# A change to a kernel

A Trainium2 kernel in raw Bass. Each change is traced through the code before it is run; then its result is given, and at the end why.

## The inputs

From the reference program:

~~~python
D_MODEL = 1024
BATCH = 1
SEQ = 256
DEPTH = 2
N_A_LAYERS = DEPTH // 2
N_B_LAYERS = DEPTH - N_A_LAYERS
CONV_WIDTH = 3
FFN_HIDDEN = -(-8 * D_MODEL // (3 * 256)) * 256
N_HEADS = 16
N_KV_GROUPS = 4
HEADS_PER_GROUP = N_HEADS // N_KV_GROUPS
HEAD_DIM = 64
L_CMP = 32
D_CMP = 16
L_SLC = 64
N_SEL = 16
WINDOW = 512
CMP_HIDDEN = 256
Q_BLOCK = 64
N_KV_SETS = 6
RMS_EPS = 1e-5
NEG_INF = -1e30
FORCE_BONUS = 1e4
DEPTH_2 = 1
ATTN_WIDTH = D_MODEL // 2
ATTN_HEAD_DIM = 64
N_ATTN_HEADS = ATTN_WIDTH // ATTN_HEAD_DIM
MLSTM_WIDTH = D_MODEL - ATTN_WIDTH
N_MLSTM_HEADS = 4
MLSTM_HEAD_DIM = MLSTM_WIDTH // N_MLSTM_HEADS
MLSTM_CHUNK = 64
CONV_WIDTH_2 = 4
DILATED_PATTERNS = ((128, 1), (512, 4), (2048, 16))
ATTN_BLOCK = 128
ATTN_SCALE = ATTN_HEAD_DIM ** -0.5
D_FF = ((8 * D_MODEL // 3 + 255) // 256) * 256
N_MOD = 6
RMS_EPS_2 = 1e-6
IN_COLS = sum(IN_SPLITS)
_drawn_inputs = setup_inputs
def setup_inputs(seed=0):
    out = dict(first_inputs(seed))
    for name, value in second_inputs(seed + 1).items():
        if name != "x":
            out[name + "_2"] = value
    return out
def setup_inputs(seed=0):
    import zlib
    import numpy as np
    out = dict(_drawn_inputs(seed))
    spreads = {}
    factors = {'kv_norm': 7.14,
     'cmp_pe_k': 8.0,
     'cmp_pe_v': 8.0,
     'b_norm': 8.0,
     'f_norm': 2.959,
     'g_mix_2': 4.337,
     'b_conv_2': 64.0,
     'b_igate_2': 200.0,
     'q_norm_g_2': 8.0,
     'k_norm_g_2': 8.0,
     'mlstm_norm_g_2': 19.65,
     'g_ffn_2': 4.078}
    for name, (base, spread) in spreads.items():
        noise = np.random.default_rng([zlib.crc32(name.encode()), seed]).standard_normal(out[name].shape)
        drawn = base * np.exp(spread * noise) if base else spread * noise
        out[name] = __import__('jax').numpy.asarray(drawn.astype(out[name].dtype))
    for name, factor in factors.items():
        out[name] = (out[name] * factor).astype(out[name].dtype)
    return out
~~~

## The kernel

This version passes the check below. Parts that the changes do not touch are left out, as marked.

~~~python
from contextlib import ExitStack
import concourse.bass as bass
from concourse import mybir
F32 = mybir.dt.float32
F32R = mybir.dt.float32r
ALU = mybir.AluOpType
ACT = mybir.ActivationFunctionType
AX_X = mybir.AxisListType.X
P = 128
T = 256
TT = T // P
D = 1024
KT = D // P
FFN = 2816
FT = FFN // P
NH, NG = 16, 4
HD = 64
NH2 = 8
NM = 4
NEG = -1e30
SLOPES = [2.0 ** (-8.0 * (h + 1) / NH) for h in range(NH)]
# ... lines 22 to 33 left out
KV = F0 + FT
QG = KV + 6
WO = QG + 4
F1 = WO + 4
MX = F1 + FT
MO = MX + 14
F2 = MO + 4
GTOTAL = F2 + FT
FFNS = (F0, F1, F2)
MX_QA, MX_KA, MX_VA, MX_QM, MX_KM, MX_VM, MX_OG = (MX + 2 * n for n in range(7))
def plan_chunks():
    chunks, chunk_of = [], {}
    def steps(first, n, pair):
        for g in range(first, first + n, 2):
            chunk_of[g] = chunk_of[g + 1] = len(chunks)
            chunks.append(("pair" if pair else "flat", g))
    steps(CV, 8, True)
    steps(BG, 4, False)
# ... lines 52 to 60 stand in the diff
    steps(MO, 4, False)
    steps(F2, FT, True)
    return chunks, chunk_of
CHUNKS, CHUNK_OF = plan_chunks()
def layer_kernel(nc, t, out, last_stage=7):
    ctx = ExitStack()
    def sb(name, shape, dt=F32, on=ctx):
        return on.enter_context(nc.sbuf_tensor(name, shape, dt))
    def sem(name):
        return ctx.enter_context(nc.semaphore(name))
# ... lines 71 to 74 left out
    opa_hi = sb("opa_hi", [P, KT, T], F32R)
    opa_lo = sb("opa_lo", [P, KT, T], F32R)
    ybuf = sb("ybuf", [P, KT, T])
    silu_g = sb("silu_g", [P, 2, T])
# ... lines 79 to 82 left out
    ident = sb("ident", [P, P])
    ones = sb("ones", [P, P])
    ones64 = sb("ones64", [P, P])
    eps = sb("eps", [P, 2])
# ... lines 87 to 92 left out
    qg_hi = sb("qg_hi", [P, KT, 48], F32R)
    qg_lo = sb("qg_lo", [P, KT, 48], F32R)
# ... lines 95 to 101 stand in the diff
    fac = sb("fac", [P, 3, 4])
# ... lines 103 to 107 left out
    lstm_mask = sb("lstm_mask", [P, 384])
    sel4 = sb("sel4", [NM, NM, P])
    small = sb("small", [P, 64])
    cfac = sb("cfac", [P, 2, TT, 8])
    over = ExitStack()
# ... lines 113 to 115 left out
    over = ExitStack()
    qk_a = sb("qk_a", [P, KT, T], on=over)
    v_a = sb("v_a", [P, TT, 512], on=over)
# ... lines 119 to 129 stand in the diff
    opb_lo = sb("opb_lo", [P, KT, T], F32R, on=over_b)
    d_raw = sb("d_raw", [P, 2, 2, D], on=over_b)
# ... lines 132 to 134 left out
    over_b = ExitStack()
    e_buf = sb("e_buf", [P, 3, 768], on=over_b)
    pt_buf = sb("pt_buf", [P, 2, 384], on=over_b)
# ... lines 138 to 147 left out
    w2_v = sb("w2_v", [P, 2, HD], on=over_b)
    over_b.close()
# ... lines 150 to 164 stand in the diff
    prow = sb("prow", [P, 2, P], on=over_b)
    over_b.close()
    sb("over_b_extent", [P, 12288])
    ps = ctx.enter_context(nc.psum_tensor("ps", [P, 8, 512], F32))
    x_loaded, par_loaded, side_loaded = sem("x_loaded"), sem("par_loaded"), sem("side_loaded")
# ... lines 170 to 178 left out
    g_done, g_evac = sem("g_done"), sem("g_evac")
    d_done = sem("d_done")
    opa_hi_made, opa_made = sem("opa_hi_made"), sem("opa_made")
# ... lines 182 to 191 left out
                                                     sem("hid_hi_made"), sem("hid_lo_made"))
# ... lines 193 to 199 stand in the diff
    scored, shifted, exp_made, scaled = sem("scored"), sem("shifted"), sem("exp_made"), sem("scaled")
    pt_done, pt_slc, pt_win, pv_done = sem("pt_done"), sem("pt_slc"), sem("pt_win"), sem("pv_done")
# ... lines 202 to 211 stand in the diff
                                                      sem("abs_made"), sem("num_made"))
# ... lines 213 to 219 stand in the diff
    def halves(ap):
        return ap.rearrange("p k (two n) -> p k two n", two=2)
# ... lines 222 to 228 stand in the diff
        return tile[:, :, :].rearrange("p k t -> p (k t)").rearrange("p (a d) -> p a d", a=TT)
    def w1_view(slot):
        return g_raw[:, slot, :, :].rearrange("p k n -> p (k n)").rearrange("p (l n) -> p l n", l=16)
    def par_col(name, i=0, n=1):
        return par[:, ROWS[name] + i:ROWS[name] + i + n]
# ... lines 234 to 242 left out
    def mod_col(i):
# ... lines 244 to 249 stand in the diff
    cmax = small[:, 16:48]
    q_gain = small[:, 8:9]
# ... lines 252 to 384 left out
        for a, lo, w in ((1, 0, 256), (0, 256, 128)):
# ... lines 386 to 408 left out
        for lo, w in ((0, 256), (256, 128)):
# ... lines 410 to 459 left out
    def _(act):
        def split_g(g):
            if g >= glimit:
                return
            c = CHUNK_OF[g]
            act.wait_ge(g_loaded[c % 2], 32 * (c // 2 + 1))
            if g >= 2:
                act.wait_ge(g_done, g - 1)
            paired = CHUNKS[c][0] == "pair"
            act.activation(part_view(g_hi, g, paired), raw_step(g), ACT.Copy).then_inc(g_hi_made, 1)
# ... lines 470 to 535 left out
        for name in ("q_norm_g_2", "k_norm_g_2"):
            r0 = ROWS[name] - P
            for lo in (0, HD):
# ... lines 539 to 546 stand in the diff
        act.wait_ge(side_loaded, 64)
        act.activation(qg_hi[:, :, :], qg_raw[:, :, :], ACT.Copy).then_inc(side_hi, 1)
        act.activation(if_hi[:, :, :], if_raw[:, :, :], ACT.Copy).then_inc(side_hi, 1)
# ... lines 550 to 566 left out
        if last_stage >= 3:
            norm_root(2, [(opa_hi, opa_hi_made, Y_BASE[2], None), (opb_hi, opb_hi_made, Y_BASE[2] + 8, None)])
            for s in range(6):
                act.wait_ge(g_done, KV + s + 1)
                tiles = pair(gbank(KV + s))
                if s < 2:
# ... lines 573 to 575 left out
                    act.activation(x[HD:P, :, 0, 0:T - 1], tiles[0:HD, :, 1:T], ACT.Copy).then_inc(kv_copied, 1)
                elif s in (2, 4):
                    k = k_dup[:, (s - 2) // 2, :, :].rearrange("p (t two) n -> p t two n", two=2)
# ... lines 579 to 584 stand in the diff
            act.wait_ge(cmp_hid_done, 2)
            for a in range(2):
# ... lines 587 to 618 stand in the diff
        if last_stage >= 4:
            ffn(1)
        if last_stage >= 5:
            norm_root(4, [])
            norm_root(5, [(opa_hi, opa_hi_made, Y_BASE[5], 0)])
            for s in range(14):
                g = MX + s
                act.wait_ge(g_done, g + 1)
                if MX_QM <= g < MX_VM:
                    n = g - MX_QM
                    if n >= 1:
# ... lines 630 to 687 stand in the diff
            for s in range(4):
                act.wait_ge(g_done, MO + s + 1)
# ... lines 690 to 693 left out
    def _(dve):
        links = [0]
        def own(ins):
            links[0] += 1
            ins.then_inc(dve_own, 1)
            dve.wait_ge(dve_own, links[0])
        def split_g(g):
            if g >= glimit:
                return
            paired = CHUNKS[CHUNK_OF[g]][0] == "pair"
            dve.wait_ge(g_hi_made, g + 1)
            dve.tensor_tensor(part_view(g_lo, g, paired), raw_step(g), part_view(g_hi, g, paired).bitcast(F32),
                              ALU.subtract).then_inc(g_lo_made, 1)
# ... lines 707 to 728 left out
        def fill_a(fill, gain, bias=None):
# ... lines 730 to 780 left out
        def evac(ins, g):
            ins.then_inc(g_evac, 1)
            dve.wait_ge(g_evac, evacs(g))
# ... lines 784 to 791 left out
        for n, (hi, lo, raw) in enumerate(((qg_hi, qg_lo, qg_raw), (if_hi, if_lo, if_raw))):
# ... lines 793 to 822 left out
        if last_stage >= 3:
# ... lines 824 to 827 left out
            def cmp_blocks(w):
                pe = par_col("cmp_pe_v" if w else "cmp_pe_k", 0, 16)
                for q in range(2):
                    x = x_cmp[:, w, :, 16 * q:16 * q + 256].rearrange("p g (n l two) -> p l g n two", l=8, two=2)
                    e = pe[:, 8 * q:8 * q + 8].unsqueeze(2).unsqueeze(3).to_broadcast([P, 8, NG, 16])
                    dve.tensor_tensor(b_cmp[:, 8 * q:8 * q + 8, :, :], x[:, :, :, :, 0], e, ALU.add).then_inc(b_cmp_made, 1)
            for s in range(6):
# ... lines 835 to 844 left out
                elif s in (2, 4):
                    k = k_dup[:, (s - 2) // 2, :, :].rearrange("p (t two) n -> p t two n", two=2)
                    dve.tensor_copy(k[0:HD, :, 1, :], tiles[HD:P])
                    dve.wait_ge(kv_copied, 2 + s // 2)
# ... lines 849 to 864 stand in the diff
# ... lines 865 to 867 left out
            dve.tensor_tensor(vc_blk[:, :, :], v, blk16.unsqueeze(2).to_broadcast([P, 8, HD]),
                              ALU.mult).then_inc(kc_made, 1)
# ... lines 870 to 881 left out
            for b in range(2):
                last = dve.tensor_tensor(cfac[:, b, :, :], c[:, b, :, :], gate0[:, b, :, :], ALU.mult)
            own(last)
            own(dve.tensor_tensor(cfac[:, :, :, :], cfac[:, :, :, :],
# ... lines 886 to 895 stand in the diff
                    own(dve.reciprocal(fac[:, p % 3, :], zsum[:, p % 3, :]))
                    g2 = gates[:, :, 3 * p + 1:3 * p + 3]
# ... lines 898 to 904 left out
                if h < NH:
                    dve.wait_ge(scored, h + 1)
                    dve.wait_ge(bias_made, h + 1)
                    for a, b, lo, w in ((1, 0, 0, 256), (1, 1, 256, 256), (0, 0, 512, 128), (0, 1, 640, 128)):
                        i = 2 * a + b
                        src = ps[:, 2 * (h % 2) + (1 - a), b * w:(b + 1) * w]
                        bias = bias_h[:, h % 2, 0:256] if a else bias_h[:, h % 2, 256:384]
# ... lines 912 to 922 stand in the diff
        if last_stage >= 5:
# ... lines 924 to 933 left out
            for s in range(14):
# ... lines 935 to 942 left out
                elif g < MX_VM:
                    n = g - MX_QM
                    dve.wait_ge(z_copied, n + 1)
                    for a in range(2):
# ... lines 947 to 954 left out
                        for w in (1, 2, 3):
# ... lines 956 to 958 left out
                            if w < 3:
                                own(ins)
                    ins.then_inc(conv_made, 1)
# ... lines 962 to 1001 stand in the diff
# ... lines 1002 to 1011 left out
                if h < NH2:
                    dve.wait_ge(scored, NH + h + 1)
                    dve.wait_ge(consts, c_dil)
                    for a, lo, w in ((1, 0, 256), (0, 256, 128)):
                        last = dve.tensor_tensor_reduce(e_dil[:, h % 3, lo:lo + w], ps[:, h % 2, lo:lo + w],
# ... lines 1017 to 1045 stand in the diff
                dve.tensor_tensor(x, x, og_s[:, m, :], ALU.mult).then_inc(mix_made, 1)
                dve.wait_ge(opa_hi_made, 8 * A_FILL["mix"] + 5 + m)
                dve.tensor_tensor(opa_lo[:, 4 + m, :], x, opa_hi[:, 4 + m, :].bitcast(F32),
                                  ALU.subtract).then_inc(opa_made, 1)
# ... lines 1050 to 1066 left out
    def _(pe):
        def g_step(g, hi, lo, ready, tokens_out=False, slots=None, bank=None, waited=False):
# ... lines 1069 to 1086 left out
            mm.then_inc(g_done, 1)
        def g_free(g):
            for f, first in enumerate(FFNS):
# ... lines 1090 to 1095 stand in the diff
        def filled(signal, before, per=1):
# ... lines 1097 to 1162 left out
        if last_stage >= 3:
# ... lines 1164 to 1170 stand in the diff
                for a in range(2):
                    for l in range(16):
                        mm = pe.matmul(ps[:, w, a * 64:(a + 1) * 64], w1_view(c % 2)[:, l, a * P:(a + 1) * P],
                                       b_cmp[:, l, :, :].rearrange("p g n -> p (g n)"), start=(l == 0), stop=(l == 15))
# ... lines 1175 to 1187 stand in the diff
                pe.matmul(ps[:, 2, 0:64], w2_k[:, a, :, :].rearrange("p w n -> p (w n)"),
# ... lines 1189 to 1208 left out
            def scores(h):
# ... lines 1210 to 1212 left out
                for a, w in ((1, 256), (0, 128)):
                    for b in range(2):
                        mm = pe.matmul(ps[:, 2 * (h % 2) + (1 - a), b * w:(b + 1) * w],
                                       q_t[lo:lo + HD, h // 2, a * P:(a + 1) * P], k_dup[lo:lo + HD, b, g, 0:w],
# ... lines 1217 to 1222 stand in the diff
                pe.wait_ge(scaled, h + 1)
                if h >= 1:
                    pe.wait_ge(pt_slc, h)
                    pe.wait_ge(pt_win, h)
# ... lines 1227 to 1251 left out
        if last_stage >= 5:
# ... lines 1253 to 1260 left out
            for s in range(14):
# ... lines 1262 to 1293 stand in the diff
                lo, j = HD * (h % 2), h // 2
# ... lines 1295 to 1300 left out
            for h in range(NH2):
# ... lines 1302 to 1317 left out
                pe.matmul(o[:, P:T], v_a[:, 1, h * HD:(h + 1) * HD], pt_dil[:, h % 2, 256:384], start=False, stop=True,
                          skip_group_check=True).then_inc(pv_done, 1)
            pe.wait_ge(shifted, NH + NH2)
# ... lines 1321 to 1352 stand in the diff
            ffn(2, 6, "n6")
# ... lines 1354 to 1377 left out
~~~

## The check

Each version is built for the chip and then run in the instruction-level simulator with its race detector on. The run must end, and the outputs must be finite and agree with the reference within bounds. A version can fail by a data race, a semaphore race, a deadlock, NaN or inf, wrong values, a read of memory that it has not written, or a refusal by the build. The simulator fills memory that was never written with NaN and refuses most reads of bytes that still belong to an earlier tile. The race detector takes semaphore waits and drains, with what follows from them, as order. Queue order serves between TensorE's matmuls and transposes, except in the row-tile case below; on another engine it does not order a compute instruction's write after an earlier compute instruction's read, whatever the distance. It also counts as data races, when nothing orders them, two engines on one PSUM bank and 32-partition quadrant, reads included; two matmuls from different row tiles of one tiling mode into one bank and quadrant; and two Pool instructions in which different Q7 cores both read or both write the same 16 partitions, the cores being counted from each operand's start partition. A wait on an engine's compute instruction covers its earlier compute instructions. Most reads of SBUF or PSUM bytes last written under another tensor's name are refused, padding included.

## Change 1, to the kernel above

~~~diff
--- before.py
+++ after.py
@@ -52,9 +52,9 @@
     steps(AO, 4, False)
     steps(F0, FT, True)
     steps(KV, 6, False)
+    steps(QG, 4, False)
     chunks.append(("cmp", 0))
     chunks.append(("cmp", 1))
-    steps(QG, 4, False)
     steps(WO, 4, False)
     steps(F1, FT, True)
     steps(MX, 14, False)
@@ -95,7 +95,7 @@
     if_raw = sb("if_raw", [P, KT, 8])
     if_hi = sb("if_hi", [P, KT, 8], F32R)
     if_lo = sb("if_lo", [P, KT, 8], F32R)
-    if_bias = sb("if_bias", [P, 8])
+    if_bias = sb("if_bias", [NM, 2])
     gates = sb("gates", [P, TT, 48])
     nmax = sb("nmax", [P, 3, 4])
     zsum = sb("zsum", [P, 3, 4])
@@ -119,11 +119,9 @@
     qk_m = sb("qk_m", [P, KT, T], on=over)
     v_m = sb("v_m", [P, TT, 512], on=over)
     og_s = sb("og_s", [P, NM, T], on=over)
-    if_tok = sb("if_tok", [P, TT, 8], on=over)
-    if_tmp = sb("if_tmp", [P, TT, 3, 4], on=over)
     a_col = sb("a_col", [P, TT, NM], on=over)
     comb = sb("comb", [16, 2, T], on=over)
-    sb("pad_a", [P, 8192 - 7168 - 16 - 24 - 8 - 512], on=over)
+    sb("pad_a", [P, 8192 - 7168 - 8 - 512], on=over)
     ctx.push(over)
     over_b = ExitStack()
     opb_hi = sb("opb_hi", [P, KT, T], F32R, on=over_b)
@@ -150,15 +148,12 @@
     over_b = ExitStack()
     e_dil = sb("e_dil", [P, 3, 384], on=over_b)
     pt_dil = sb("pt_dil", [P, 2, 384], on=over_b)
-    qk_rt = sb("qk_rt", [P, 2, T], on=over_b)
     rows = sb("rows", [NM, 7, T], on=over_b)
     ones_row = sb("ones_row", [NM, T], on=over_b)
-    decay = sb("decay", [P, 2, 384], on=over_b)
-    s_lstm = sb("s_lstm", [P, 2, 384], on=over_b)
-    l_abs = sb("l_abs", [P, 2, T], on=over_b)
-    l_emt = sb("l_emt", [P, 2, T], on=over_b)
-    l_num = sb("l_num", [P, 2, T], on=over_b)
-    l_sq = sb("l_sq", [P, 2, T], on=over_b)
+    decay = sb("decay", [P, NM, 384], on=over_b)
+    l_abs = sb("l_abs", [P, NM, T], on=over_b)
+    l_emt = sb("l_emt", [P, NM, T], on=over_b)
+    l_sq = sb("l_sq", [P, NM, T], on=over_b)
     mix = sb("mix", [P, KT, T], on=over_b)
     over_b.close()
     over_b = ExitStack()
@@ -193,7 +188,8 @@
     kv_copied = sem("kv_copied")
     b_cmp_made, cmp_hid_done, cmp_hid_silu = sem("b_cmp_made"), sem("cmp_hid_done"), sem("cmp_hid_silu")
     kc_done, kc_made = sem("kc_done"), sem("kc_made")
-    gate_done, gate_exp, gates_made = sem("gate_done"), sem("gate_exp"), sem("gates_made")
+    gate_done, gate_exp, gate_turned, gates_made = (sem("gate_done"), sem("gate_exp"), sem("gate_turned"),
+                                                    sem("gates_made"))
     cs_done, cs_shift, cs_exp, cs_made = sem("cs_done"), sem("cs_shift"), sem("cs_exp"), sem("cs_made")
     pct_done, pct_made = sem("pct_done"), sem("pct_made")
     bias_made = sem("bias_made")
@@ -202,10 +198,9 @@
     comb_done = sem("comb_done")
     z_copied, conv_made = sem("z_copied"), sem("conv_made")
     qk_sq, qk_ss, qk_root, qk_made = sem("qk_sq"), sem("qk_ss"), sem("qk_root"), sem("qk_made")
-    og_exp = sem("og_exp")
-    if_done, if_in, if_abs, if_tok_made = sem("if_done"), sem("if_in"), sem("if_abs"), sem("if_tok_made")
-    rows_turned, rows_made, a_turned, a_made = (sem("rows_turned"), sem("rows_made"),
-                                                sem("a_turned"), sem("a_made"))
+    og_made = sem("og_made")
+    if_done, if_in, if_abs = sem("if_done"), sem("if_in"), sem("if_abs")
+    rows_made, a_turned, a_made = sem("rows_made"), sem("a_turned"), sem("a_made")
     m_cast, arg_made, decay_made, emt_made = (sem("m_cast"), sem("arg_made"), sem("decay_made"),
                                               sem("emt_made"))
     ls_done, ls_made, num_done, abs_made, num_made = (sem("ls_done"), sem("ls_made"), sem("num_done"),
@@ -213,7 +208,7 @@
     lsq_made, lss_done, lroot_made, mix_made = (sem("lsq_made"), sem("lss_done"), sem("lroot_made"),
                                                 sem("mix_made"))
     out_turned, out_made = sem("out_turned"), sem("out_made")
-    act_own, dve_own, pool_own = sem("act_own"), sem("dve_own"), sem("pool_own")
+    dve_own = sem("dve_own")
     conv_ready_made = sem("conv_ready_made")
     c_basic, c_block1 = 6, 6 + 21
     c_comb, c_dil = c_block1 + 3, c_block1 + 3 + 6
@@ -222,7 +217,7 @@
     def pair(bank, n=T):
         return ps[:, bank, 0:2 * n].rearrange("p (a n) -> p a n", a=2)
     def evacs(g):
-        return g + 1 - FT * sum(g >= f + FT for f in FFNS)
+        return g + 1 - FT * sum(g >= f + FT for f in FFNS) - max(0, min(2, g + 1 - MX_OG))
     def gbank(g):
         return 4 + g % 4
     def token_view(tile):
@@ -244,6 +239,7 @@
         return mod[:, i:i + 1]
     q_t = ybuf
     pct = silu_g
+    gate_row = silu_g[0:48, 0, :]
     vrep = hid
     ctmp = e_buf[:, 2, 0:2 * T]
     blk16 = small[:, 0:8]
@@ -539,8 +535,8 @@
                 act.dma_start(prow[r0:r0 + 1, 1, lo:lo + HD], t[name]).then_inc(par_loaded, 16)
         act.dma_start(qg_raw[:, :, :], by_tile(t["b_w_qg"][0])[:, :, D:D + 48]).then_inc(side_loaded, 16)
         act.dma_start(if_raw[:, :, :], by_tile(t["w_in_2"][0])[:, :, 3584:3592]).then_inc(side_loaded, 16)
-        act.dma_start(if_bias[:, 0:4], t["b_igate_2"].to_broadcast([P, 4])).then_inc(side_loaded, 16)
-        act.dma_start(if_bias[:, 4:8], t["b_fgate_2"].to_broadcast([P, 4])).then_inc(side_loaded, 16)
+        for i, name in enumerate(("b_igate_2", "b_fgate_2")):
+            act.dma_start(if_bias[:, i:i + 1], t[name].rearrange("a n -> n a")).then_inc(side_loaded, 16)
         act.wait_ge(consts, c_basic)
         split_g(0)
         split_g(1)
@@ -579,6 +575,9 @@
                     act.activation(k[0:HD, :, 0, :], tiles[0:HD], ACT.Copy)
                     act.activation(k[HD:P, :, 0, :], tiles[0:HD], ACT.Copy).then_inc(kv_copied, 1)
                 split_g(KV + s + 2)
+            for s in range(2):
+                act.wait_ge(g_done, QG + s + 1)
+                split_g(QG + s + 2)
             act.wait_ge(cmp_hid_done, 1)
             act.activation(hid_cmp[:, 0, :, :, :].rearrange("p a g n -> p (a g n)"), ps[:, 0, 0:128],
                            ACT.Silu).then_inc(cmp_hid_silu, 1)
@@ -587,32 +586,33 @@
                 src = ps[:, 1, a * 64:(a + 1) * 64].rearrange("p (g n) -> p g n", g=NG)
                 act.activation(vrep[:, a, 0:P].rearrange("p (g h n) -> p g h n", g=NG, h=2),
                                src.unsqueeze(2).to_broadcast([P, NG, 2, 16]), ACT.Silu).then_inc(cmp_hid_silu, 1)
-            for s in range(4):
-                act.wait_ge(g_done, QG + s + 1)
-                split_g(QG + s + 2)
             act.wait_ge(gate_done, 1)
-            act.activation(gates[:, :, :].rearrange("p a n -> p (a n)"), ps[:, 3, 256:352], ACT.Exp,
-                           scale=-1.0).then_inc(gate_exp, 1)
+            act.activation(gate_row[:, :], ps[0:48, 3, 0:T], ACT.Exp, scale=-1.0).then_inc(gate_exp, 1)
             act.wait_ge(cs_shift, 1)
             act.activation(ctmp, ctmp, ACT.Exp).then_inc(cs_exp, 1)
             act.wait_ge(pct_done, 1)
             act.activation(pct[:, :, :].rearrange("p a n -> p (a n)"), ps[:, 7, :], ACT.Copy).then_inc(pct_made, 1)
-            for h in range(NH + 2):
-                if h >= 2:
-                    act.wait_ge(pt_done, h - 1)
-                    act.activation(pt_buf[:, 0, :], ps[:, 4, 0:384], ACT.Copy).then_inc(pt_slc, 1)
+            for h in range(NH + 3):
+                if h >= 4 and h % 2 == 0:
+                    j = (h - 4) // 2
+                    act.wait_ge(pv_done, 2 * j + 2)
+                    act.activation(opa_hi[:, j, :], ps[:, 6 + j % 2, 0:T], ACT.Copy).then_inc(opa_hi_made, 1)
                 if h < NH:
                     act.wait_ge(shifted, h + 1)
-                    for a, b, lo, w in ((1, 0, 0, 256), (1, 1, 256, 256), (0, 0, 512, 128), (0, 1, 640, 128)):
-                        e = e_buf[:, h % 3, lo:lo + w]
-                        i = 2 * a + b
-                        last = act.activation(e, e, ACT.Exp, bias=nmax[:, h % 3, i:i + 1], scale=-1.0,
-                                              accum_out=zsum[:, h % 3, i:i + 1])
-                    last.then_inc(exp_made, 1)
-                if h >= 3 and h % 2 == 1:
-                    j = (h - 3) // 2
-                    act.wait_ge(pv_done, 2 * j + 2)
-                    act.activation(opa_hi[:, j, :], ps[:, 6 + j % 2, 0:T], ACT.Copy).then_inc(opa_hi_made, 1)
+                for a in (1, 0):
+                    if h < NH:
+                        for b in range(2):
+                            lo, w, i = (256 * b, 256, 2 + b) if a else (512 + 128 * b, 128, b)
+                            e = e_buf[:, h % 3, lo:lo + w]
+                            last = act.activation(e, e, ACT.Exp, bias=nmax[:, h % 3, i:i + 1], scale=-1.0,
+                                                  accum_out=zsum[:, h % 3, i:i + 1])
+                        if a == 0:
+                            last.then_inc(exp_made, 1)
+                    if a == 1 and 1 <= h <= NH:
+                        act.wait_ge(pt_done, h)
+                        act.activation(pt_buf[:, 0, :], ps[:, 4, 0:384], ACT.Copy).then_inc(pt_slc, 1)
+                if h in (3, 6):
+                    split_g(WO + (h - 3) // 3)
             for s in range(4):
                 act.wait_ge(g_done, WO + s + 1)
                 split_g(WO + s + 2)
@@ -630,58 +630,69 @@
                         act.wait_ge(conv_made, n)
                     act.activation(zpad[:, :, 4:T + 4], pair(gbank(g)), ACT.Copy).then_inc(z_copied, 1)
                 split_g(g + 2)
+                if s < 4:
+                    act.wait_ge(g_evac, evacs(g))
+                    act.activation(ybuf[:, 2 * s:2 * s + 2, :], qk_a[:, 2 * s:2 * s + 2, :], ACT.Square).then_inc(qk_sq, 1)
+                if s == 1:
+                    act.wait_ge(if_in, 2)
+                    act.activation(rows[:, 5, :], rows[:, 1, :], ACT.Abs).then_inc(if_abs, 1)
+                    act.wait_ge(if_abs, 1)
+                    act.activation(rows[:, 5, :], rows[:, 5, :], ACT.Exp, scale=-1.0).then_inc(if_abs, 1)
+                if s == 2:
+                    act.wait_ge(if_abs, 2)
+                    act.activation(rows[:, 5, :], rows[:, 5, :], ACT.Ln, bias=1.0).then_inc(if_abs, 1)
+                if 2 <= s < 6:
+                    j = s - 2
+                    act.wait_ge(qk_ss, j + 1)
+                    act.activation(ybuf[:, 2 * j:2 * j + 2, :], pair(j % 2), ACT.Ln, scale=1.0 / HD,
+                                   bias=eps[:, 1:2]).then_inc(qk_root, 1)
+                if s == 5:
+                    act.wait_ge(qk_root, 4)
+                    for j in range(4):
+                        y = ybuf[:, 2 * j:2 * j + 2, :]
+                        act.activation(y, y, ACT.Exp, scale=-0.5).then_inc(qk_root, 1)
                 if MX_QM <= g < MX_VM:
                     act.wait_ge(conv_made, n + 1)
                     m = qk_m[:, 2 * n:2 * n + 2, :]
                     act.activation(m, m, ACT.Silu).then_inc(conv_ready_made, 1)
                 if g >= MX_OG:
                     n = g - MX_OG
-                    act.activation(og_s[:, 2 * n:2 * n + 2, :], pair(gbank(g)), ACT.Exp, scale=-1.0).then_inc(og_exp, 1)
+                    act.activation(og_s[:, 2 * n:2 * n + 2, :], pair(gbank(g)), ACT.Sigmoid).then_inc(og_made, 1)
         if last_stage >= 6:
-            for j in range(4):
-                act.wait_ge(g_evac, evacs(MX + j))
-                act.activation(ybuf[:, 2 * j:2 * j + 2, :], qk_a[:, 2 * j:2 * j + 2, :], ACT.Square).then_inc(qk_sq, 1)
-            for j in range(4):
-                act.wait_ge(qk_ss, j + 1)
-                act.activation(ybuf[:, 2 * j:2 * j + 2, :], pair(j), ACT.Sqrt, scale=1.0 / HD,
-                               bias=eps[:, 1:2]).then_inc(qk_root, 1)
-            act.wait_ge(if_in, 1)
-            act.activation(if_tmp[:, :, 0, :], if_tok[:, :, 4:8], ACT.Abs).then_inc(act_own, 1)
-            act.wait_ge(act_own, 1)
-            act.activation(if_tmp[:, :, 1, :], if_tmp[:, :, 0, :], ACT.Exp, scale=-1.0).then_inc(act_own, 1)
-            act.wait_ge(act_own, 2)
-            act.activation(if_tmp[:, :, 2, :], if_tmp[:, :, 1, :], ACT.Ln, bias=1.0).then_inc(if_abs, 1)
-            for h in range(NH2 + 2):
-                if h >= 2:
-                    act.wait_ge(pt_done, NH + h - 1)
-                    act.activation(pt_dil[:, h % 2, :], ps[:, 4 + h % 2, 0:384], ACT.Copy).then_inc(pt_slc, 1)
+            for h in range(NH2 + 3):
+                if h >= 4 and h % 2 == 0:
+                    j = (h - 4) // 2
+                    act.wait_ge(pv_done, NH + 2 * j + 2)
+                    act.activation(opa_hi[:, j, :], ps[:, 6 + j % 2, 0:T], ACT.Copy).then_inc(opa_hi_made, 1)
                 if h < NH2:
                     act.wait_ge(shifted, NH + h + 1)
-                    for a, lo, w in ((1, 0, 256), (0, 256, 128)):
-                        e = e_dil[:, h % 3, lo:lo + w]
-                        last = act.activation(e, e, ACT.Exp, bias=nmax[:, h % 3, a:a + 1], scale=-1.0)
-                    last.then_inc(exp_made, 1)
-                if h >= 3 and h % 2 == 1:
-                    j = (h - 3) // 2
-                    act.wait_ge(pv_done, NH + 2 * j + 2)
-                    act.activation(opa_hi[:, j, :], ps[:, 6 + j % 2, 0:T], ACT.Copy).then_inc(opa_hi_made, 1)
+                    act.activation(e_dil[:, h % 3, 0:256], e_dil[:, h % 3, 0:256], ACT.Exp,
+                                   bias=nmax[:, h % 3, 1:2], scale=-1.0)
+                if 1 <= h <= NH2:
+                    act.wait_ge(pt_done, NH + h)
+                    act.activation(pt_dil[:, (h - 1) % 2, :], ps[:, 4 + (h - 1) % 2, 0:384], ACT.Copy).then_inc(pt_slc, 1)
+                if h < NH2:
+                    act.activation(e_dil[:, h % 3, 256:384], e_dil[:, h % 3, 256:384], ACT.Exp,
+                                   bias=nmax[:, h % 3, 0:1], scale=-1.0).then_inc(exp_made, 1)
             for m in range(NM):
-                b = m % 2
-                if m >= 2:
-                    act.wait_ge(num_made, m - 1)
                 act.wait_ge(arg_made, m + 1)
-                act.activation(l_emt[:, b, :], ps[:, b, T:2 * T], ACT.Exp, scale=-1.0).then_inc(emt_made, 1)
-                act.activation(decay[:, b, 0:256], decay[:, b, 0:256], ACT.Exp, bias=a_col[:, 0, m:m + 1])
-                act.activation(decay[:, b, 256:384], decay[:, b, 256:384], ACT.Exp,
+                act.activation(l_emt[:, m, :], ps[:, m, T:2 * T], ACT.Exp, scale=-1.0).then_inc(emt_made, 1)
+                act.activation(decay[:, m, 0:256], decay[:, m, 0:256], ACT.Exp, bias=a_col[:, 0, m:m + 1])
+                act.activation(decay[:, m, 256:384], decay[:, m, 256:384], ACT.Exp,
                                bias=a_col[:, 1, m:m + 1]).then_inc(decay_made, 1)
+            for m in range(NM):
                 act.wait_ge(num_done, m + 1)
-                act.activation(l_abs[:, b, :], ps[:, 4 + b, T:2 * T], ACT.Abs).then_inc(abs_made, 1)
-                act.wait_ge(num_made, m + 1)
-                act.activation(l_sq[:, b, :], mix[:, 4 + m, :], ACT.Square).then_inc(lsq_made, 1)
-            for j in range(2):
-                act.wait_ge(lss_done, 2 * j + 2)
-                act.activation(mix[:, 2 * j:2 * j + 2, :], pair(6 + j), ACT.Sqrt, scale=1.0 / P,
-                               bias=eps[:, 1:2]).then_inc(lroot_made, 1)
+                act.activation(l_abs[:, m, :], ps[:, m, T:2 * T], ACT.Abs).then_inc(abs_made, 1)
+                if m >= 1:
+                    act.wait_ge(num_made, m)
+                    act.activation(l_sq[:, m - 1, :], mix[:, 3 + m, :], ACT.Square).then_inc(lsq_made, 1)
+            act.wait_ge(num_made, NM)
+            act.activation(l_sq[:, NM - 1, :], mix[:, 3 + NM, :], ACT.Square).then_inc(lsq_made, 1)
+            act.wait_ge(lss_done, NM)
+            act.activation(mix[:, 0:4, :], ps[:, 0:4, 0:T], ACT.Ln, scale=1.0 / P, bias=eps[:, 1:2]).then_inc(lroot_made, 1)
+            act.wait_ge(lroot_made, 1)
+            for m in range(NM):
+                act.activation(mix[:, m, :], mix[:, m, :], ACT.Exp, scale=-0.5).then_inc(lroot_made, 1)
             for m in range(NM):
                 act.wait_ge(mix_made, m + 1)
                 act.activation(opa_hi[:, 4 + m, :], mix[:, 4 + m, :], ACT.Copy).then_inc(opa_hi_made, 1)
@@ -849,16 +860,17 @@
                     evac(dve.tensor_copy(k[HD:P, :, 1, :], tiles[HD:P]), g)
                 else:
                     evac(dve.tensor_copy(v_tok[:, (s - 3) // 2, :, :], tiles), g)
-                if s == 5:
-                    dve.wait_ge(cmp_hid_done, 1)
-                    cmp_blocks(1)
                 split_g(g + 2)
             for s in range(4):
                 g = QG + s
                 dve.wait_ge(g_done, g + 1)
                 evac(dve.tensor_scalar(q_t[:, 2 * s:2 * s + 2, :], pair(gbank(g)), HD ** -0.5, None, ALU.mult), g)
-                split_g(g + 2)
-            dve.wait_ge(gate_exp, 1)
+                if s < 2:
+                    split_g(g + 2)
+            dve.wait_ge(cmp_hid_done, 1)
+            cmp_blocks(1)
+            dve.wait_ge(gate_turned, 1)
+            own(dve.tensor_copy(gates[:, :, :], ps[:, 3, 256:352].rearrange("p (a n) -> p a n", a=TT)))
             own(dve.tensor_scalar(gates[:, :, :], gates[:, :, :], 1.0, None, ALU.add))
             dve.reciprocal(gates[:, :, :], gates[:, :, :]).then_inc(gates_made, 1)
             dve.wait_ge(kc_done, 1)
@@ -886,10 +898,7 @@
                                   any_vis[:, :].unsqueeze(1).unsqueeze(3).to_broadcast([P, 2, TT, 8]), ALU.mult))
             f = cfac[:, :, :, :].rearrange("p b a h -> p (b a h)")
             dve.tensor_tensor(c4(ctmp), c4(ctmp), f.unsqueeze(2).to_broadcast([P, 32, 16]), ALU.mult).then_inc(cs_made, 1)
-            for h in range(NH + 2):
-                if h >= 2:
-                    dve.wait_ge(pt_done, h - 1)
-                    dve.tensor_copy(pt_buf[:, 1, :], ps[:, 5, 0:384]).then_inc(pt_win, 1)
+            for h in range(NH + 3):
                 if 1 <= h <= NH:
                     p = h - 1
                     dve.wait_ge(exp_made, p + 1)
@@ -912,11 +921,16 @@
                         last = dve.tensor_tensor_reduce(e_buf[:, h % 3, lo:lo + w], src, bias, -1.0, 3.0e38,
                                                         ALU.add, ALU.min, nmax[:, h % 3, i:i + 1])
                     last.then_inc(shifted, 1)
-                if h >= 3 and h % 2 == 1:
-                    j = (h - 3) // 2
+                if 1 <= h <= NH:
+                    dve.wait_ge(pt_done, h)
+                    dve.tensor_copy(pt_buf[:, 1, :], ps[:, 5, 0:384]).then_inc(pt_win, 1)
+                if h >= 4 and h % 2 == 0:
+                    j = (h - 4) // 2
                     dve.wait_ge(opa_hi_made, 8 * A_FILL["attn"] + j + 1)
                     dve.tensor_tensor(opa_lo[:, j, :], ps[:, 6 + j % 2, 0:T], opa_hi[:, j, :].bitcast(F32),
                                       ALU.subtract).then_inc(opa_made, 1)
+                if h in (3, 6):
+                    split_g(WO + (h - 3) // 3)
             add_product(WO)
         if last_stage >= 4:
             ffn(1, 3, "n3", gain_of("f_norm", 8), None)
@@ -962,40 +976,35 @@
                 elif g < MX_OG:
                     n = g - MX_VM
                     evac(dve.tensor_copy(v_m[:, :, n * T:(n + 1) * T], tiles), g)
-                else:
-                    n = g - MX_OG
-                    o = og_s[:, 2 * n:2 * n + 2, :]
-                    dve.wait_ge(og_exp, n + 1)
-                    evac(dve.tensor_scalar(o, o, 1.0, None, ALU.add), g)
-                    own(dve.reciprocal(o, o))
+                if s == 1:
+                    dve.wait_ge(if_done, 1)
+                    dve.wait_ge(side_loaded, 64)
+                    for i in range(2):
+                        dve.tensor_scalar(rows[:, i, :], ps[0:NM, 2, i * T:(i + 1) * T], if_bias[:, i:i + 1], None,
+                                          ALU.add).then_inc(if_in, 1)
                 split_g(g + 2)
+                if s == 4:
+                    own(dve.memset(ones_row[:, :], 1.0))
+                    dve.wait_ge(if_abs, 3)
+                    own(dve.scalar_tensor_tensor(out=rows[:, 1, :], in0=rows[:, 1, :], scalar=0.0, in1=rows[:, 5, :],
+                                                 op0=ALU.min, op1=ALU.subtract))
+                    own(dve.tensor_tensor_scan(rows[:, 2, :], ones_row[:, :], rows[:, 1, :], 0.0, ALU.mult, ALU.add))
+                    own(dve.tensor_tensor(rows[:, 3, :], rows[:, 0, :], rows[:, 2, :], ALU.subtract))
+                    own(dve.tensor_tensor_scan(rows[:, 4, :], ones_row[:, :], rows[:, 3, :], 0.0, ALU.mult, ALU.max))
+                    dve.tensor_scalar(rows[:, 5, :], rows[:, 4, :], -1.0, None, ALU.mult)
+                    dve.tensor_tensor(rows[:, 6, :], rows[:, 2, :], rows[:, 4, :], ALU.add).then_inc(rows_made, 1)
+                if s in (10, 11):
+                    for j in (2 * s - 20, 2 * s - 19):
+                        dve.wait_ge(qk_root, 5 + j)
+                        for k in (2 * j, 2 * j + 1):
+                            ins = dve.scalar_tensor_tensor(out=qk_a[:, k, :], in0=qk_a[:, k, :],
+                                                           scalar=q_gain if k < 4 else par_col("k_norm_g_2"),
+                                                           in1=ybuf[:, k, :], op0=ALU.mult, op1=ALU.mult)
+                        ins.then_inc(qk_made, 1)
         if last_stage >= 6:
-            dve.wait_ge(if_done, 1)
-            dve.wait_ge(side_loaded, 64)
-            dve.tensor_tensor(if_tok[:, :, :], ps[:, 4, 0:16].rearrange("p (a n) -> p a n", a=TT),
-                              if_bias[:, :].unsqueeze(1).to_broadcast([P, TT, 8]), ALU.add).then_inc(if_in, 1)
-            for j in range(4):
-                dve.wait_ge(qk_root, j + 1)
-                own(dve.reciprocal(ybuf[:, 2 * j:2 * j + 2, :], ybuf[:, 2 * j:2 * j + 2, :]))
-                for k in (2 * j, 2 * j + 1):
-                    ins = dve.scalar_tensor_tensor(out=qk_a[:, k, :], in0=qk_a[:, k, :],
-                                                   scalar=q_gain if k < 4 else par_col("k_norm_g_2"),
-                                                   in1=ybuf[:, k, :], op0=ALU.mult, op1=ALU.mult)
-                ins.then_inc(qk_made, 1)
-            dve.wait_ge(if_abs, 1)
-            dve.scalar_tensor_tensor(out=if_tok[:, :, 4:8], in0=if_tok[:, :, 4:8], scalar=0.0, in1=if_tmp[:, :, 2, :],
-                                     op0=ALU.min, op1=ALU.subtract).then_inc(if_tok_made, 1)
-            dve.wait_ge(rows_turned, 1)
-            own(dve.memset(ones_row[:, :], 1.0))
-            own(dve.tensor_copy(rows[:, 0:2, :], ps[0:NM, 5, :].rearrange("p (a n) -> p a n", a=2)))
-            own(dve.tensor_tensor_scan(rows[:, 2, :], ones_row[:, :], rows[:, 1, :], 0.0, ALU.mult, ALU.add))
-            own(dve.tensor_tensor(rows[:, 3, :], rows[:, 0, :], rows[:, 2, :], ALU.subtract))
-            own(dve.tensor_tensor_scan(rows[:, 4, :], ones_row[:, :], rows[:, 3, :], 0.0, ALU.mult, ALU.max))
-            dve.tensor_scalar(rows[:, 5, :], rows[:, 4, :], -1.0, None, ALU.mult)
-            dve.tensor_tensor(rows[:, 6, :], rows[:, 2, :], rows[:, 4, :], ALU.add).then_inc(rows_made, 1)
             dve.wait_ge(a_turned, 1)
-            dve.tensor_copy(a_col[:, :, :], ps[:, 4, 16:24].rearrange("p (a n) -> p a n", a=TT)).then_inc(a_made, 1)
-            for h in range(NH2 + 2):
+            dve.tensor_copy(a_col[:, :, :], ps[:, 2, 0:8].rearrange("p (a n) -> p a n", a=TT)).then_inc(a_made, 1)
+            for h in range(NH2 + 3):
                 if 1 <= h <= NH2:
                     p = h - 1
                     dve.wait_ge(exp_made, NH + p + 1)
@@ -1017,29 +1026,32 @@
                                                         dil_mask[:, lo:lo + w], -1.0, 3.0e38, ALU.add, ALU.min,
                                                         nmax[:, h % 3, a:a + 1])
                     last.then_inc(shifted, 1)
-                if h >= 3 and h % 2 == 1:
-                    j = (h - 3) // 2
+                if h >= 4 and h % 2 == 0:
+                    j = (h - 4) // 2
                     dve.wait_ge(opa_hi_made, 8 * A_FILL["mix"] + j + 1)
                     dve.tensor_tensor(opa_lo[:, j, :], ps[:, 6 + j % 2, 0:T], opa_hi[:, j, :].bitcast(F32),
                                       ALU.subtract).then_inc(opa_made, 1)
-            for m in range(NM):
-                b = m % 2
-                dve.wait_ge(m_cast, m + 1)
-                dve.tensor_tensor(decay[:, b, 0:256], ps[:, b, 0:T], lstm_mask[:, 0:256], ALU.add)
-                dve.tensor_tensor(decay[:, b, 256:384], ps[:, b, P:T], lstm_mask[:, 256:384], ALU.add).then_inc(arg_made, 1)
+            def lstm_weights(m):
                 dve.wait_ge(ls_done, m + 1)
                 dve.wait_ge(decay_made, m + 1)
-                dve.scalar_tensor_tensor(out=s_lstm[:, b, :], in0=ps[:, 2 + b, 0:384], scalar=P ** -0.5,
-                                         in1=decay[:, b, :], op0=ALU.mult, op1=ALU.mult).then_inc(ls_made, 1)
+                dve.scalar_tensor_tensor(out=decay[:, m, :], in0=ps[:, 4 + m, 0:384], scalar=P ** -0.5,
+                                         in1=decay[:, m, :], op0=ALU.mult, op1=ALU.mult).then_inc(ls_made, 1)
+            for m in range(NM):
+                dve.wait_ge(m_cast, m + 1)
+                dve.tensor_tensor(decay[:, m, 0:256], ps[:, m, 0:T], lstm_mask[:, 0:256], ALU.add)
+                dve.tensor_tensor(decay[:, m, 256:384], ps[:, m, P:T], lstm_mask[:, 256:384], ALU.add).then_inc(arg_made, 1)
+                if m >= 1:
+                    lstm_weights(m - 1)
+            lstm_weights(NM - 1)
+            for m in range(NM):
+                d = l_abs[:, m, :]
                 dve.wait_ge(abs_made, m + 1)
                 dve.wait_ge(emt_made, m + 1)
-                own(dve.tensor_tensor(l_abs[:, b, :], l_abs[:, b, :], l_emt[:, b, :], ALU.max))
-                own(dve.reciprocal(l_abs[:, b, :], l_abs[:, b, :]))
-                dve.tensor_tensor(mix[:, 4 + m, :], ps[:, 4 + b, 0:T], l_abs[:, b, :], ALU.mult).then_inc(num_made, 1)
+                own(dve.tensor_tensor(d, d, l_emt[:, m, :], ALU.max))
+                own(dve.reciprocal(d, d))
+                dve.tensor_tensor(mix[:, 4 + m, :], ps[:, m, 0:T], d, ALU.mult).then_inc(num_made, 1)
             for m in range(NM):
-                if m % 2 == 0:
-                    dve.wait_ge(lroot_made, m // 2 + 1)
-                    own(dve.reciprocal(mix[:, m:m + 2, :], mix[:, m:m + 2, :]))
+                dve.wait_ge(lroot_made, 2 + m)
                 x = mix[:, 4 + m, :]
                 own(dve.scalar_tensor_tensor(out=x, in0=x, scalar=par_col("mlstm_norm_g_2", m), in1=mix[:, m, :],
                                              op0=ALU.mult, op1=ALU.mult))
@@ -1090,6 +1102,9 @@
                 if first <= g < first + FT:
                     pe.wait_ge(hid_made, FT * f + g - first + 1)
                     return
+            if MX_OG <= g < MX_OG + 2:
+                pe.wait_ge(og_made, g - MX_OG + 1)
+                return
             pe.wait_ge(g_evac, evacs(g))
         def no_wait(k):
             pass
@@ -1164,7 +1179,7 @@
             sum_squares(2)
             for s in range(6):
                 g_step(KV + s, opa_hi, opa_lo, a_filled("n2") if s == 0 else no_wait, tokens_out=s in (3, 5))
-            for w in range(2):
+            def cmp_hidden(w):
                 c = CHUNKS.index(("cmp", w))
                 pe.wait_ge(b_cmp_made, 2 * w + 2)
                 pe.wait_ge(g_loaded[c % 2], 32 * (c // 2 + 1))
@@ -1175,13 +1190,18 @@
                 mm.then_inc(cmp_hid_done, 1)
             for s in range(4):
                 g_step(QG + s, opb_hi, opb_lo, filled(opb_made, 4) if s == 0 else no_wait)
+            cmp_hidden(0)
             pe.wait_ge(side_lo, 2)
+            for k in range(KT):
+                for n, (w, x) in enumerate(((qg_hi, opb_hi), (qg_hi, opb_lo), (qg_lo, opb_hi))):
+                    mm = pe.matmul(ps[0:48, 3, 0:T], w[:, k, :], x[:, k, :],
+                                   start=(k == 0 and n == 0), stop=(k == KT - 1 and n == 2))
+            mm.then_inc(gate_done, 1)
+            cmp_hidden(1)
+            pe.wait_ge(gate_exp, 1)
             for a in range(TT):
-                for k in range(KT):
-                    for n, (x, w) in enumerate(((opb_hi, qg_hi), (opb_lo, qg_hi), (opb_hi, qg_lo))):
-                        mm = pe.matmul(ps[:, 3, 256 + 48 * a:304 + 48 * a], x[:, k, a * P:(a + 1) * P], w[:, k, :],
-                                       start=(k == 0 and n == 0), stop=(k == KT - 1 and n == 2))
-            mm.then_inc(gate_done, 1)
+                mm = pe.transpose(ps[:, 3, 256 + 48 * a:304 + 48 * a], gate_row[:, a * P:(a + 1) * P], ident[0:48, 0:48])
+            mm.then_inc(gate_turned, 1)
             pe.wait_ge(cmp_hid_silu, 3)
             pe.wait_ge(w2_loaded, 48)
             for a in range(2):
@@ -1217,6 +1237,7 @@
                                        start=True, stop=True)
                 mm.then_inc(scored, 1)
             pe.wait_ge(kc_made, 2)
+            pe.wait_ge(gates_made, 1)
             scores(0)
             scores(1)
             for h in range(NH):
@@ -1262,32 +1283,28 @@
                 g = MX + s
                 g_step(g, opa_hi, opa_lo, a_filled("n5") if s == 0 else no_wait,
                        tokens_out=MX_VA <= g < MX_QM or MX_VM <= g < MX_OG)
+                if s == 0:
+                    for i in range(2):
+                        for k in range(KT):
+                            for n, (w, x) in enumerate(((if_hi, opa_hi), (if_hi, opa_lo), (if_lo, opa_hi))):
+                                mm = pe.matmul(ps[0:NM, 2, i * T:(i + 1) * T], w[:, k, NM * i:NM * i + NM], x[:, k, :],
+                                               start=(k == 0 and n == 0), stop=(k == KT - 1 and n == 2))
+                    mm.then_inc(if_done, 1)
+                if 1 <= s < 5:
+                    j = s - 1
+                    pe.wait_ge(qk_sq, j + 1)
+                    if j >= 2:
+                        pe.wait_ge(qk_root, j - 1)
+                    for k in (2 * j, 2 * j + 1):
+                        mm = pe.matmul(pair(j % 2)[:, k % 2, :], ones64[:, :], ybuf[:, k, :], start=True, stop=True)
+                    mm.then_inc(qk_ss, 1)
+                if s == 8:
+                    pe.wait_ge(rows_made, 1)
+                    for a in range(TT):
+                        mm = pe.transpose(ps[:, 2, NM * a:NM * a + NM], rows[:, 3, a * P:(a + 1) * P], ident[0:NM, 0:NM])
+                    mm.then_inc(a_turned, 1)
         if last_stage >= 6:
-            g_free(MX_OG + 1)
-            for a in range(TT):
-                for k in range(KT):
-                    for n, (x, w) in enumerate(((opa_hi, if_hi), (opa_lo, if_hi), (opa_hi, if_lo))):
-                        mm = pe.matmul(ps[:, 4, 8 * a:8 * a + 8], x[:, k, a * P:(a + 1) * P], w[:, k, :],
-                                       start=(k == 0 and n == 0), stop=(k == KT - 1 and n == 2))
-            mm.then_inc(if_done, 1)
-            for k in range(KT):
-                if k % 2 == 0:
-                    pe.wait_ge(qk_sq, k // 2 + 1)
-                mm = pe.matmul(pair(k // 2)[:, k % 2, :], ones64[:, :], ybuf[:, k, :], start=True, stop=True)
-                if k % 2 == 1:
-                    mm.then_inc(qk_ss, 1)
-            pe.wait_ge(if_tok_made, 1)
-            for i in range(2):
-                for a in range(TT):
-                    mm = pe.transpose(ps[0:NM, 5, i * T + a * P:i * T + (a + 1) * P], if_tok[:, a, 4 * i:4 * i + 4],
-                                      ident[:, :])
-            mm.then_inc(rows_turned, 1)
-            pe.wait_ge(rows_made, 1)
-            for a in range(TT):
-                mm = pe.transpose(ps[:, 4, 16 + 4 * a:20 + 4 * a], rows[:, 3, a * P:(a + 1) * P], ident[0:NM, 0:NM])
-            mm.then_inc(a_turned, 1)
             pe.wait_ge(qk_made, 4)
-            pe.wait_ge(a_made, 1)
             def dil_scores(h):
                 if h >= 2:
                     pe.wait_ge(shifted, NH + h - 1)
@@ -1321,32 +1338,30 @@
             pe.wait_ge(pt_slc, NH + NH2)
             pe.wait_ge(conv_ready_made, 4)
             pe.wait_ge(opa_made, 8 * A_FILL["mix"] + 4)
-            def lstm_scores(m):
-                b = m % 2
-                if m >= 2:
-                    pe.wait_ge(num_made, m - 1)
+            def lstm_squares(m):
+                pe.wait_ge(lsq_made, m + 1)
+                pe.matmul(ps[:, m, 0:T], ones[:, :], l_sq[:, m, :], start=True, stop=True).then_inc(lss_done, 1)
+            pe.wait_ge(a_made, 1)
+            for m in range(NM):
                 for i in range(2):
-                    mm = pe.matmul(ps[:, b, i * T:(i + 1) * T], sel4[:, m, :], rows[:, 5 + i, :], start=True, stop=True)
+                    mm = pe.matmul(ps[:, m, i * T:(i + 1) * T], sel4[:, m, :], rows[:, 5 + i, :], start=True, stop=True)
                 mm.then_inc(m_cast, 1)
                 q, k = qk_m[:, m, :], qk_m[:, 4 + m, :]
-                pe.matmul(ps[:, 2 + b, 0:256], k[:, 0:P], q, start=True, stop=True)
-                pe.matmul(ps[:, 2 + b, 256:384], k[:, P:T], q[:, P:T], start=True, stop=True).then_inc(ls_done, 1)
-            lstm_scores(0)
-            lstm_scores(1)
+                pe.matmul(ps[:, 4 + m, 0:256], k[:, 0:P], q, start=True, stop=True)
+                pe.matmul(ps[:, 4 + m, 256:384], k[:, P:T], q[:, P:T], start=True, stop=True).then_inc(ls_done, 1)
             for m in range(NM):
-                b = m % 2
                 pe.wait_ge(ls_made, m + 1)
+                pe.wait_ge(emt_made, m + 1)
                 for i in range(2):
                     for s in range(2):
                         w = v_m[:, s, m * P:(m + 1) * P] if i == 0 else ones[:, :]
-                        o = ps[:, 4 + b, i * T + s * P:(i + 1) * T]
-                        x = s_lstm[:, b, 256 * s:256 + 128 * s]
+                        o = ps[:, m, i * T + s * P:(i + 1) * T]
+                        x = decay[:, m, 256 * s:256 + 128 * s]
                         mm = pe.matmul(o, w, x, start=(s == 0), stop=(s == 1), skip_group_check=True)
                 mm.then_inc(num_done, 1)
-                if m + 2 < NM:
-                    lstm_scores(m + 2)
-                pe.wait_ge(lsq_made, m + 1)
-                pe.matmul(pair(6 + m // 2)[:, b, :], ones[:, :], l_sq[:, b, :], start=True, stop=True).then_inc(lss_done, 1)
+                if m >= 1:
+                    lstm_squares(m - 1)
+            lstm_squares(NM - 1)
             for s in range(4):
                 g_step(MO + s, opa_hi, opa_lo, a_filled("mix") if s == 0 else no_wait, waited=False)
         if last_stage >= 7:
~~~

### Trace

1. Inventory.
 - Chunk list: QG's two chunks move ahead of the two cmp chunks.
 - `if_bias` becomes [4,2]. `if_tok`, `if_tmp`, `qk_rt`, `s_lstm` and `l_num` go. `decay`, `l_abs`, `l_emt` and `l_sq` get NM slots.
 - Semaphores: `gate_turned` and `og_made` are added; `act_own`, `pool_own`, `og_exp`, `if_tok_made` and `rows_turned` go.
 - `evacs` subtracts the two OG steps. `gate_row` aliases `silu_g`.
 - ACT, DVE and PE: gates are computed transposed in bank 3; QG runs before cmp; attention copies come one trip earlier and opa casts move to even trips; WO splits sit at h=3,6.
 - The if-gates and qk norms move into the MX loop (banks 0-2). The LSTM uses banks 0-3 and 4-7. Ln/Exp replace Sqrt/reciprocal.

2. Space. In `over_b`: 1152+768+1792+256+1536+3·1024+2048 = 10624 elements, under the 12288 extent. In `over`: 7168+8+512 plus a pad of 504 = 8192, as before. `comb` moves down by 40 elements; what shares those bytes is left out.

3. Chunks. KV's loop splits up to QG+1, the new two-trip loops split QG+2 and QG+3, and h=3,6 split WO and WO+1 on both ACT and DVE. For WO, ACT waits `g_done` >= WO-1; for WO+1, >= WO. QG has already reached both. The loader is left out. PE computes the slot with `CHUNKS.index(("cmp", w))`, which follows the new order.

4. cmp. PE runs QG, then `cmp_hidden(0)` needing `b_cmp_made` 2, the gate matmuls, then `cmp_hidden(1)` needing 4. DVE supplies the last two after its QG evacuations and `cmp_hid_done` 1. ACT's first wait after QG is also `cmp_hid_done` 1. No cycle appears. `cmp_hid_silu` still reaches 3.

5. Gates. The matmul takes lhsT [128,48] and rhs [128,256] and writes `ps[0:48, 3, 0:T]`. ACT exponentiates into `gate_row`, PE waits `gate_exp` 1 and transposes [48,128] with `ident[0:48, 0:48]` into columns 256..351. Does scores(1), which uses banks 2 and 3, meet DVE's read? The added `pe.wait_ge(gates_made, 1)` orders it. `pct` overwrites the same `silu_g` only after `pct_done`, a PE signal later than the transposes.

6. Attention trips. For head p, the old ACT copy came in trip p+2, after shifted p+2; the new one comes in trip p+1, also after shifted p+2. DVE's copy again follows shift(p+1). At h=1 ACT waits `pt_done` 1; PE needs scaled 1, which DVE issues in trip 1 from exp_made 1. No loop forms, because DVE raises scaled before its own `pt_done` wait. At h=16 the last copy waits `pt_done` 16. Casts at h=4,6..18 give j=0..7, and range(19) includes 18.

7. Dilated trips. DVE has no `pt_done` wait, so does `e_dil[h % 3]` get overwritten while PE still transposes head h-3? DVE first waits exp_made of head h-1, and ACT raised that after `pt_done` covering head h-2. Ordered. `pt_dil[(h-1) % 2]` keeps head parity. Casts at 4,6,8,10 give j=0..3.

8. The removed `g_free(MX_OG + 1)`. Banks holding OG results are read by ACT's Sigmoid. PE's first writes to banks 4-7 afterwards are the dilated transposes, which need probabilities, hence exp_made, hence an ACT instruction after both Sigmoids. The `og_s` read by DVE follows from the same chain. Later g steps wait `og_made`. `evacs(MO)` is lower by 2, matching the two missing increments.

9. if-gates. PE writes bank 2 on partitions 0-3 after MX+0; the second group's start clears bits, not data, as the Trainium skill's PSUM page states, and the first group is complete. DVE at s=1 writes rows 0 and 1, with `if_in` 2. ACT runs Abs (1), waits, Exp (2), then at s=2 Ln (3). DVE at s=4 waits 3 before changing rows 1 and 5. All arithmetic links use `own`; `rows_made` covers row 5. PE transposes row 3 at s=8 into bank 2, and `a_made` guards the LSTM's reuse. Whether the mask work in the left-out lines uses bank 2 is not visible.

10. qk norm. At s=0 ACT waits `g_evac` and squares. PE at s=1..4 uses banks 0,1,0,1; for j=2 it waits `qk_root` 1, for j=3 it waits 2. ACT raises root 1 at s=2 from qk_ss 1, and root 2 at s=3 from qk_ss 2 (PE s=2). PE s=3 therefore needs ACT s=2, which needs only `g_done` MX+3 and PE s=1. No cycle. After 4 roots, Exp raises 5..8; DVE at s=10 and 11 waits 5,6 and 7,8. `ybuf` was last needed for the n5 fill, complete before MX+0's `g_done`. `qk_made` 4 precedes the dilated scores in banks 0/1.

11. LSTM. PE casts into bank m and scores into bank 4+m. Are these free? shifted covers 0/1, `a_made` bank 2, `pt_slc` 4/5, `opa_made` 6/7. ACT's emt read of bank m follows `arg_made`, so DVE has left that bank. PE rewrites bank m after `ls_made` and `emt_made`. `abs_made` orders DVE behind ACT in the same bank. `lstm_squares(m)` waits `lsq_made`, which follows `num_made`. ACT issues emt for all m before any num_done wait, and DVE's weights lag by one: at m=3 it adds the mask, then weights 2, then weights 3. No deadlock.

12. Final root. Ln reads `ps[:, 0:4, 0:T]` after `lss_done` 4 and raises 1; the Exps raise 2..5, and DVE waits 2+m. exp(-0.5·ln(x/P+eps)) equals the old reciprocal root. For the gates, adding 1 and taking the reciprocal after the transpose gives the same sigmoid.

13. Remaining: `if_bias` loads [4,1] columns from a [1,4] tensor. Four side DMAs still make 64.

14. Weighing. No printed line yields a fault. The riskiest new access is the dilated transposes' reuse of the OG banks without `g_free`, closed by ACT's `exp_made` increments following Sigmoid. Residual risk lies in left-out lines: `comb`'s shifted bytes, the d_raw loader gate over the enlarged LSTM buffers, and bank 2 during MX. A pass is forecast.

Verdict before the run: it passes the check (chance of passing: 75 in 100).

### Result

The version passed the check.

## Why change 1 passed

A near version failed with a data race:

~~~text
PsumBankConflict: PSUM bank conflict (core 0): Activation READ(ps) and the earlier PE WRITE(ps) both use PSUM bank 4, partitions 0-31, and nothing orders them: the earlier instruction is PE instruction #5925 and engine Activation is only synchronized with PE instructions through #5918.
Prior Instruction I-8192 :  PE Matmult wait:S[opa_made]>=50 out=[dt.float32@ps_set+2048:[[4096, 128], [1, 256]]] in=[dt.float32r@opa_hi_set+256:[[2048, 128], [1, 256]], dt.float32r@g_hi_set+256:[[4096, 128], [1, 128]]] start_tensor_calc=False stop_tensor_calc=False tile_size=(128, 128) tile_position=(0, 0) 
[cut]
~~~

From that version to this one:

~~~diff
--- before.py
+++ after.py
@@ -690,5 +690,5 @@
             act.activation(l_sq[:, NM - 1, :], mix[:, 3 + NM, :], ACT.Square).then_inc(lsq_made, 1)
             act.wait_ge(lss_done, NM)
-            act.activation(mix[:, 0:4, :], ps[:, 4:8, 0:T], ACT.Ln, scale=1.0 / P, bias=eps[:, 1:2]).then_inc(lroot_made, 1)
+            act.activation(mix[:, 0:4, :], ps[:, 0:4, 0:T], ACT.Ln, scale=1.0 / P, bias=eps[:, 1:2]).then_inc(lroot_made, 1)
             act.wait_ge(lroot_made, 1)
             for m in range(NM):
@@ -1341,5 +1341,5 @@
             def lstm_squares(m):
                 pe.wait_ge(lsq_made, m + 1)
-                pe.matmul(ps[:, 4 + m, 0:T], ones[:, :], l_sq[:, m, :], start=True, stop=True).then_inc(lss_done, 1)
+                pe.matmul(ps[:, m, 0:T], ones[:, :], l_sq[:, m, :], start=True, stop=True).then_inc(lss_done, 1)
             pe.wait_ge(a_made, 1)
             for m in range(NM):
~~~

The easiest place to break is the overlap of the first `MO` step with the mLSTM root. `g_step(MO + s, ...)` takes `opa` tiles as they arrive: the message's matmul waits only `S[opa_made]>=50` and reads `opa_hi_set+256`, the second tile, an attention tile finished before the mLSTM part. So PE can write the step's bank, offset 2048 = bank 4, while ACT is still at its root. PE has no wait on `lroot_made` there.

The near version put the sums in `ps[:, 4 + m, 0:T]` and read them with `ps[:, 4:8, 0:T]`. ACT's `lss_done` wait covered PE only through #5918, and the write is #5925; the text of the reading instruction is cut, but the Ln is the only ACT read that the diff moves out of bank 4.

Here `ps[:, m, 0:T]` and `ps[:, 0:4, 0:T]` keep the root in banks 0 to 3, while `4 + g % 4` keeps MO in 4 to 7. The last mLSTM reads of banks 4 to 7 are DVE's `ps[:, 4 + m, 0:384]`, covered by PE's `ls_made` waits. Banks 0 to 3 are reused for the squares only after `lsq_made`, which follows `num_made`.

The deciding rule, two engines on one bank and quadrant need an order even for a read, comes from the message and the Trainium skill's PSUM page.

On a chip. No chip run of this version is shown, and a pass in the simulator leaves that open.

The trace in hindsight. The forecast was right. Two details are false, and neither changes the verdict. Step 14 says that the dilated transposes reuse the OG banks. The message puts the first `MO` step in bank 4, so the two OG steps before it used banks 6 and 7, while the transposes go to banks 4 and 5. The sums that `opa_hi` is cast from, in `6 + j % 2`, are what reuse the OG banks, and they come later in the same chain. Step 10 says that ACT at s=2 needs only `g_done` and PE s=1. It also needs DVE's `g_evac` there and, through s=1, `if_in` 2, but DVE raises these from PE steps no later than s=2, so no cycle forms. Steps 11 and 12 carry the pass: they close bank m's reuse through `ls_made`, `emt_made`, `num_made` and `lsq_made`, and place the Ln on banks 0 to 3. Neither asks what PE writes next: the `MO` step in banks 4 to 7 beside the root is never examined. Step 14 named the dilated transposes as riskiest instead. Step 11's list of freed banks also omits bank 3. The sums recount: 10624 elements in step 2, casts j=0..7 in step 6, root counts 1..8 in step 10. Steps 2, 3, 9 and 14 left doubts on unseen lines; the pass settles, for the simulator, `comb`'s moved bytes, the `d_raw` loads over larger buffers and bank 2 during MX.

To carry over. When a change moves a reduction's PSUM banks, find the next matmul step on PE that waits only for its early operand tiles, and check that its bank differs from every bank another engine may still be reading.
